# A change to a kernel

A Trainium2 kernel in raw Bass. Each change is traced through the code before it is run; then its result is given, and at the end why.

## The inputs

From the reference program:

~~~python
D_MODEL = 1024
BATCH = 1
SEQ = 512
DEPTH = 1
DEC_BATCH = 8
DEC_SEQ = 4
PAST_LEN = 256
PAGE_SIZE = 128
N_META = 16
EPS = 1e-6
D_FF = 2816
NH_M = 4
DH_M = D_MODEL // NH_M
D_M = NH_M * DH_M
CONV_W = 4
CHUNK_M = 64
NH_D = 8
DH_D = D_MODEL // (2 * NH_D)
DK_D = 2 * DH_D
DV_D = 2 * DH_D
D_D = NH_D * DV_D
ROT_DIM = DH_D // 4
ROPE_THETA = 500000.0
Q_BLOCK = 128
IN_WIDTHS = (D_M, D_M, NH_M, NH_M, NH_D * DK_D, NH_D * DK_D, D_D, D_MODEL, D_MODEL)
N_IN = sum(IN_WIDTHS)
kernel_name = "mlstm_diffattn_gated_hybrid_step"
~~~

The reference program's inputs, by name, type and shape:

~~~text
x_prompt: float32 [1, 512, 1024]
x_sample: float32 [8, 4, 1024]
cache_k: float32 [1, 20, 128, 8, 128]
cache_v: float32 [1, 20, 128, 8, 128]
page_table: int32 [8, 2]
state_C: float32 [1, 8, 4, 256, 256]
state_n: float32 [1, 8, 4, 256]
state_m: float32 [1, 8, 4]
state_conv: float32 [1, 8, 3, 1024]
meta_tokens: float32 [16, 1024]
ffn1_norm: float32 [1, 1024]
ffn1_w_gate: float32 [1, 1024, 2816]
ffn1_w_up: float32 [1, 1024, 2816]
ffn1_w_down: float32 [1, 2816, 1024]
mix_norm: float32 [1, 1024]
w_in: float32 [1, 1024, 7176]
conv_w: float32 [1, 4, 1024]
conv_b: float32 [1, 1024]
w_mq: float32 [1, 4, 256, 256]
w_mk: float32 [1, 4, 256, 256]
w_mv: float32 [1, 4, 256, 256]
b_igate: float32 [1, 4]
b_fgate: float32 [1, 4]
mlstm_norm: float32 [1, 4, 256]
lambda_q1: float32 [1, 64]
lambda_k1: float32 [1, 64]
lambda_q2: float32 [1, 64]
lambda_k2: float32 [1, 64]
subln: float32 [1, 128]
w_proj_a: float32 [1, 1024, 1024]
w_proj_b: float32 [1, 1024, 1024]
w_out: float32 [1, 1024, 1024]
ffn2_norm: float32 [1, 1024]
ffn2_w_gate: float32 [1, 1024, 2816]
ffn2_w_up: float32 [1, 1024, 2816]
ffn2_w_down: float32 [1, 2816, 1024]
final_norm: float32 [1024]
~~~

## The kernel

This version passes the check below. Parts that the changes do not touch are left out, as marked.

~~~python
from contextlib import ExitStack
import numpy as np
import concourse.bass as bass
from concourse import mybir
D = 1024
SEQ, NMETA, NB, DSEQ = 512, 16, 8, 4
PAST, PAGE = 256, 128
DFF = 2816
HM, DHM = 4, 256
HD, DHD = 8, 64
ROT, THETA = 16, 500000.0
EPS = 1e-6
LAMBDA_INIT = 0.2
NP_ = SEQ + NMETA
NS = NB * DSEQ
T = NP_ + NS
H2 = T // 2
DT = D // 128
FT = DFF // 128
KD = FT // 2
N_POOL = NB * (PAST // PAGE) * 5 // 4
OFF_XM, OFF_OM, OFF_GATE = 0, D, 2 * D
OFF_QKV = 2 * D + 2 * HM
OFF_GA = OFF_QKV + 3 * D
# ... lines 25 to 37 stand in the diff
C_M0 = C_SA + 16
C_M1 = C_M0 + 1
C_EPS = C_M1 + 1
# ... lines 41 to 46 left out
C_N = C_LNE + 1
# ... lines 48 to 53 left out
def constants():
# ... lines 55 to 64 left out
    pos = np.concatenate([np.arange(NP_), np.tile(PAST + np.arange(DSEQ), NB)]).astype(np.float32)
    freq = (np.float32(THETA) ** (-np.arange(half, dtype=np.float32) / np.float32(half))).astype(np.float32)
    ang = pos[None, :] * freq[:, None]
    c[:, C_COS:C_COS + T] = 1.0
    for base in (0, 64):
        for o in (0, half):
# ... lines 71 to 77 stand in the diff
    r = np.arange(128)
    w = np.full((128, 60), NEG)
    for k in range(DSEQ):
        w[:, 28 + k] = np.where(k <= r % DSEQ, 0.0, NEG)
    c[:, C_WM:C_WM + 60] = w
    own = r[r % 32 < 8]
    c[own, C_SA + (own // 32) * DSEQ + own % DSEQ] = 1.0
# ... lines 85 to 95 left out
def build(nc, ins, outs, const_ap):
# ... lines 97 to 103 left out
    with ctx:
        cursor = [16512]
        def at(name, shape, dt, offset=None):
            size = int(np.prod(shape[1:])) * 4
            if offset is None:
                offset = cursor[0]
                cursor[0] += (size + 31) // 32 * 32
            return nc.alloc_sbuf_tensor_at(name, shape, dt, offset=offset)
        X = at("X", [128, DT, T], f32)
        xn0 = cursor[0]
        xn_hi = at("xn_hi", [128, DT, T], f32r)
        xn_lo = at("xn_lo", [128, DT, T], f32r)
        slots = cursor[0]
# ... lines 117 to 120 left out
        con = at("con", [128, C_N], f32)
        ones = at("ones", [128, 128], f32)
# ... lines 123 to 125 left out
        rstd = at("rstd", [128, T], f32)
        small = at("small", [128, 64], f32)
        R = cursor[0]
# ... lines 129 to 140 left out
        RQ = R + EXT * DT * 4 + TB4
        E = at("E", [128, DT, EXT], f32, R)
        cc = at("cc", [128, DT, T], f32, R + EXT * DT * 4)
        qm = at("qm", [128, DT, T], f32, RQ)
        km = at("km", [128, DT, T], f32, RQ + TB4)
        RV = RQ + 2 * TB4
        vtok = at("vtok", [128, 6, D], f32, RV)
# ... lines 148 to 154 stand in the diff
        rn = at("rn", [128, T], f32, RW + 5 * T * 4 + 1792 + 64)
        REND = 229344
        acc = at("acc", [128, T], f32, RW + 2048)
        sq = at("sq", [128, T], f32, RW + 2048 + T * 4)
        rh = at("rh", [128, T], f32, RW + 2048 + 2 * T * 4)
        junk = at("junk", [112, 5, D], f32, R + FT * T * 4)
        dg = at("dg", [112, 5, 112], f32, RW + 2048 + 2 * T * 4)
        assert R + 2 * FT * T * 4 <= RW + 2048
        gw = at("gw", [128, DT, 36], f32, RQ)
        gw_hi = at("gw_hi", [128, DT, 36], f32r, RQ + 1152)
        gw_lo = at("gw_lo", [128, DT, 36], f32r, RQ + 2304)
        sconv = at("sconv", [24, D], f32, RQ + 4096)
        cvt = at("cvt", [128, DT, 27], f32, slots + 24576)
# ... lines 168 to 173 stand in the diff
        assert slots + 32768 + 1024 <= slots_end
        kwb = at("kwb", [128, 2, DHM], f32, R + 6 * D * 4)
        qs2 = at("qs2", [128, DT, 2, NS], f32, R + 6 * D * 4 + 2048)
        nst = at("nst", [NB, HM, DHM], f32, R + 6 * D * 4 + 4096)
        assert R + 6 * D * 4 + 8192 <= RQ
        cpo = rstd[:, 0:2 * DHM].rearrange("p (a k) -> p a k", a=2)
        iqs = tA[:, 0:256]
        npo = tA[:, 256:512]
        hm_hi = at("hm_hi", [128, DT, T], f32r, R)
# ... lines 183 to 189 stand in the diff
        assert HD * T <= 6 * D
        qkv = at("qkv", [128, 3 * DT, T], f32, R)
        assert R + 3 * TB4 <= RQ + TB4
        Pat = [at(f"Pat{i}", [128, 2, NP_], f32, R + 2 * TB4 + 2 * NP_ * 4 * i) for i in range(4)]
        q4 = at("q4", [128, HD, 32], f32, R + 2 * TB4 + 8 * NP_ * 4)
        assert 8 * NP_ * 4 + HD * 32 * 4 <= TB4
# ... lines 196 to 216 left out
        ps = ctx.enter_context(nc.psum_tensor("ps", [128, 8, 512], f32))
# ... lines 218 to 238 left out
        nqs = tB[:, 0:256].rearrange("p (i s) -> p i s", i=DT)
        inter = tB[:, 256:512].rearrange("p (i s) -> p i s", i=DT)
        ident = con[:, C_ID:C_ID + 128]
        def sem(name):
            return ctx.enter_context(nc.semaphore(name))
# ... lines 244 to 249 left out
        evac = [sem(f"evac{s}") for s in range(2)]
        tile_hi, tile_lo, om_prod = sem("tile_hi"), sem("tile_lo"), sem("om_prod")
# ... lines 252 to 264 left out
        def two_tiles(name, n, w, off, c0=0):
# ... lines 266 to 269 left out
        p_om = two_tiles("om", DT // 2, win, OFF_OM, NMETA)
# ... lines 271 to 273 left out
        p_a = Phase("pa", DT, DT, (win, ins["w_proj_a"][0]), 128, (OFF_GA, 0), c0=NMETA)
# ... lines 275 to 293 left out
        def split_hi(act, p, j, s):
            act.wait_ge(loaded[s], (j + p.before) * 16)
            act.wait_ge(mm_done[s], j + p.before)
            act.activation(w_hi[s][:, 0:p.nk, :], raw[s][:, 0:p.nk, :], ACT.Copy).then_inc(hi_done[s], 1)
        def split_lo(v, p, j, s):
            v.wait_ge(hi_done[s], j + p.before)
            v.tensor_tensor(w_lo[s][:, 0:p.nk, :], raw[s][:, 0:p.nk, :],
                            w_hi[s][:, 0:p.nk, :].bitcast(f32), ALU.subtract).then_inc(lo_done[s], 1)
        def first_product(pe, p, r, s, ks):
            pe.wait_ge(evac[s], p.ev0)
# ... lines 304 to 313 left out
        def product(pe, p, j, s, bank, x_hi, x_lo, k0=0, first=True, last=True, tiles=None, tile_at=None):
            pe.wait_ge(lo_done[s], j + (p.before + 1))
            for half in range(2):
                cols = slice(p.c0 + half * p.half, p.c0 + (half + 1) * p.half)
                for k in range(p.nk):
                    if tiles is not None and half == 0:
                        pe.wait_ge(tiles, k + 1 if tile_at is None else tile_at(k0 + k))
                    for a, (w, x) in enumerate(((w_hi, x_hi), (w_hi, x_lo), (w_lo, x_hi))):
                        mm = pe.matmul(ps[:, bank + half, 0:p.half], w[s][:, k, :], x[:, k0 + k, cols],
                                       start=first and k == 0 and a == 0,
                                       stop=last and k == p.nk - 1 and a == 2)
            mm.then_inc(mm_done[s], 1)
        def two(bank, p=up1):
# ... lines 327 to 337 left out
        def begin(eng, name):
            for s in (pe_stage, act_stage, dve_stage):
                eng.wait_ge(s, STAGES.index(name))
# ... lines 341 to 361 left out
        def ring_bank(n):
            return 2 * (n % 4)
# ... lines 364 to 395 left out
        stored = sem("stored")
        st_state = [sem(f"st_state{i}") for i in range(3)]
# ... lines 398 to 404 stand in the diff
        ss_ready, r0_ready, dg_ready = sem("ss_ready"), sem("r0_ready"), sem("dg_ready")
        lam_full, sx_full = sem("lam_full"), sem("sx_full")
# ... lines 407 to 420 left out
        iqs_ready, ib_full, ip_ready = sem("iqs_ready"), sem("ib_full"), sem("ip_ready")
        fill_full, fill_done = sem("fill_full"), sem("fill_done")
        bM_full, bM_ready, bm_full, bm_ready = sem("bM_full"), sem("bM_ready"), sem("bm_full"), sem("bm_ready")
        wt_ready, we_ready, om_gated = sem("wt_ready"), sem("we_ready"), sem("om_gated")
        sc_full, p_ready, num_full, sqh_ready = sem("sc_full"), sem("p_ready"), sem("num_full"), sem("sqh_ready")
        ssh_full, u_ready, ln_ready, fac_ready, hm_ready = (sem("ssh_full"), sem("u_ready"), sem("ln_ready"),
                                                            sem("fac_ready"), sem("hm_ready"))
# ... lines 428 to 435 left out
        osb_ready, ob_full, ob_ready = sem("osb_ready"), sem("ob_full"), sem("ob_ready")
        osq_ready, ofac_ready, on_ready, ohi_ready = sem("osq_ready"), sem("ofac_ready"), sem("on_ready"), sem("ohi_ready")
# ... lines 438 to 443 stand in the diff
                ITEMS.append((h, i))
                if h % 4 == 0 and i == 1:
# ... lines 446 to 458 left out
        def _(sp):
            xp = ins["x_prompt"][0]
            sp.dma_start(con[:, 0:128], const_ap[:, 0:128]).then_inc(in_id, 16)
# ... lines 462 to 474 left out
            sp.dma_start(con[:, 128:C_N], const_ap[:, 128:C_N]).then_inc(in_c, 16)
# ... lines 476 to 500 left out
            def load_state(n):
                h, b = pairs[n]
                quad = n // 4
                if quad >= 3:
                    sp.wait_ge(st_state[quad % 3], 64 * (quad // 3))
# ... lines 506 to 536 left out
            for n in range(len(pairs)):
                h, b = pairs[n]
                sp.wait_ge(c_new, n + 1)
                sp.dma_start(C_sample[0, b, h].rearrange("(v p) k -> p v k", p=128),
                             Cb[:, n % 12, :, :]).then_inc(st_state[n // 4 % 3], 16)
# ... lines 542 to 553 left out
            for i, quads in enumerate((3, 3, 2)):
                sp.wait_ge(st_state[i], 64 * quads)
# ... lines 556 to 607 left out
        def _(pe):
# ... lines 609 to 620 left out
            def first(p, r):
# ... lines 622 to 624 left out
            def up(p):
                def body(j, _q, _jn):
                    pe.wait_ge(evac[0], j + p.ev0)
                    product(pe, p, j, 0, 0, xn_hi, xn_lo)
                    pe.wait_ge(evac[1], j + p.ev0)
                    product(pe, p, j, 1, 2, xn_hi, xn_lo)
                loop(pe, p, body, first=1)
            def down_tile(p, u, j, e, tiles=None):
                at_ = None if tiles is None else lambda k: u.lo0 + k + 1
                pe.wait_ge(evac[e], j + p.ev0)
# ... lines 635 to 663 left out
            def pair(p, xs_, first=0):
                def body(j, _q, _jn):
                    for s in range(2):
                        pe.wait_ge(evac[s], j + p.ev0)
                        product(pe, p, j, s, 2 * s, *xs_[s])
                loop(pe, p, body, first=first)
            xn = (xn_hi, xn_lo)
# ... lines 671 to 679 left out
            transpose(ps[:, ring_bank(0), 0:G_N], vecs[:, :], G_N).then_inc(ring_full, 1)
# ... lines 681 to 715 left out
            pe.matmul(ps[:, 6, 0:1], ones[0:1, :], lam2[:, 2:3], start=True, stop=True).then_inc(lam_full, 1)
            pe.wait_ge(glo, 1)
            pe.wait_ge(rn_ready, 2)
            for half in range(2):
                cols = slice(half * H2, (half + 1) * H2)
                for k in range(DT):
                    for a, (w, x) in enumerate(((gw_hi, xn_hi), (gw_hi, xn_lo), (gw_lo, xn_hi))):
# ... lines 723 to 725 left out
            end(pe, pe_stage)
            begin(pe, "project")
# ... lines 728 to 740 stand in the diff
                ring_free(pe, pj("cv", 0))
                pe.wait_ge(cv_ready, 2)
                transpose8(pj("cv", 0), lambda i: cvt[:, i, :], 27)
            def gate_cols():
# ... lines 745 to 747 left out
                for blk, (t0, nt) in enumerate(BLOCKS):
                    for w, r in enumerate((1, 0)):
                        if blk == 5:
                            for c in range(4):
# ... lines 752 to 757 stand in the diff
                    mm = pe.matmul(ps[:, ring_bank(n) + 1, 32 * h:32 * h + 32],
                                   con[0:HM, C_SEL + 128 * h:C_SEL + 128 * h + 128], wrow, start=True, stop=True)
# ... lines 760 to 849 left out
            def back_q(n):
                pe.wait_ge(iqs_ready, n + 1)
                pe.wait_ge(fill_done, min(n + 1, 4))
                if n >= 1:
                    pe.wait_ge(ip_ready, n)
# ... lines 855 to 857 left out
            def fill(n):
                kind = FILLS[n]
                if n >= 1:
                    pe.wait_ge(ip_ready, n)
# ... lines 862 to 865 left out
                elif kind == "nf":
                    for blk in range(5):
                        nt = BLOCKS[blk][1]
                        for j in range(HM):
                            mm = pe.matmul(ps[32 * j:32 * j + 32, 7, 0:DHM], ones[0:nt, 0:32],
                                           ktok[0:nt, blk, DHM * j:DHM * j + DHM], start=blk == 0, stop=blk == 4,
                                           skip_group_check=True)
# ... lines 873 to 895 left out
                final_c(7, part)
            back_q(7)
# ... lines 898 to 904 stand in the diff
                    mm.then_inc(sc_full, 1)
# ... lines 906 to 915 stand in the diff
                for o in range(2):
                    for half in range(2):
                        mm = pe.matmul(ps[:, bank + half, 0:H2], ones[:, :], tC[:, o, half * H2:(half + 1) * H2],
                                       start=o == 0, stop=o == 1, skip_group_check=True)
                mm.then_inc(ssh_full, 1)
            def values(h):
# ... lines 922 to 943 stand in the diff
                                pe.wait_ge(den_ready, h)
                            else:
                                pe.wait_ge(c_fin, 8)
# ... lines 947 to 963 stand in the diff
                                      start=blk == 0, stop=True, skip_group_check=True)
                        q0 = max(t0, SPLIT)
# ... lines 966 to 971 stand in the diff
                values(h)
            pe.wait_ge(bm_ready, HM)
            pe.wait_ge(evac[0], p_om.ev0)
            product(pe, p_om, 0, 0, 0, xn_hi, xn_lo)
            pe.wait_ge(hm_ready, 2 * HM)
            squares_sum(HM - 1, 4)
            end(pe, pe_stage)
            pe.wait_ge(evac[1], p_om.ev0)
# ... lines 980 to 987 stand in the diff
            pair(p_kv, (xn, xn))
            end(pe, pe_stage)
            begin(pe, "rotary")
            n = first_job["rotary"]
            for kind, i in ROTARY:
# ... lines 993 to 1000 left out
                else:
                    t0, nt = BLOCKS[i]
# ... lines 1003 to 1008 left out
            def scores(g):
# ... lines 1010 to 1026 left out
                for m in range(2):
                    mm = pe.matmul(ps[:, b + m, q0:nk], ident_r[:, :], neg_r[:, :], start=False, stop=True,
                                   skip_group_check=True)
# ... lines 1030 to 1046 left out
            def output(g):
# ... lines 1048 to 1054 left out
                nq = 128
                if i == 3:
                    nq = 144
# ... lines 1058 to 1171 left out
        def _(act):
# ... lines 1173 to 1193 left out
            def gated(p, func, to_hi):
                act.activation(small[0:1, 60:61], con[0:1, 0:1], func)
                def body(j, q, jn):
# ... lines 1197 to 1200 left out
                    if to_hi is not None:
                        act.wait_ge(evac[1], j + (p.ev0 + 1))
# ... lines 1203 to 1255 left out
            def hi(i):
                x_done(act, i)
                copy(xn_hi[:, i, :], X[:, i, :], scale=gcol[:, G_FFN1 + i:G_FFN1 + i + 1]).then_inc(xhi_ready, 1)
# ... lines 1259 to 1285 left out
            act.activation(r0[:, 0:5], r0[:, 0:5], ACT.Ln, bias=con[0:112, C_EPS:C_EPS + 1], scale=1.0 / D).then_inc(rn_log, 1)
            act.wait_ge(rn_log, 1)
            act.activation(r0[:, 0:5], r0[:, 0:5], ACT.Exp, scale=-0.5).then_inc(r0_ready, 1)
# ... lines 1289 to 1294 left out
            act.activation(lam2[:, 0:2], lam2[:, 0:2], ACT.Exp).then_inc(lam_exp, 1)
# ... lines 1296 to 1310 left out
            begin(act, "project")
            act.wait_ge(row_arg, 1)
            act.activation(rows[:, 2, :], rows[:, 2, :], ACT.Exp).then_inc(row_fun, 1)
            act.wait_ge(row_fun, 1)
# ... lines 1315 to 1321 stand in the diff
                copy(tok((qm if kind == "q" else km)[:, i, :]), two(b), 1.0 if kind == "q" else DHM ** -0.5).then_inc(ring_act, 1)
            for blk in range(3):
                value_out(blk)
            act.wait_ge(row_arg, 2)
            act.activation(rows[:, 0, :], rows[:, 0, :], ACT.Exp).then_inc(row_fun, 1)
            act.activation(wrow, wrow, ACT.Exp).then_inc(row_fun, 1)
# ... lines 1328 to 1336 left out
            def c_out(n):
# ... lines 1338 to 1340 left out
                copy(cpo[:, n % 2, :], ps[:, 6, DHM:2 * DHM]).then_inc(c_fin, 1)
            act.wait_ge(stored, 64)
            for n in range(8):
# ... lines 1344 to 1353 left out
                copy(iqs, ps[:, 6, 0:DHM]).then_inc(iqs_ready, 1)
                if n < 2:
# ... lines 1356 to 1358 left out
                    else:
                        copy(npo, ps[:, 7, 0:DHM]).then_inc(fill_done, 1)
# ... lines 1361 to 1363 left out
            end(act, act_stage)
            def weights(h):
# ... lines 1366 to 1373 stand in the diff
                act.wait_ge(ln_ready, 1 if h0 == 0 else 2)
                act.activation(fac4[:, h0:h1, :], fac4[:, h0:h1, :], ACT.Exp, scale=-0.5).then_inc(fac_ready, 1)
# ... lines 1376 to 1379 left out
            for h in range(HM):
                act.wait_ge(bm_full, h + 1)
                act.activation(tok(rstd[:, :]), two(0), ACT.Exp, bias=con[:, C_LNE:C_LNE + 1], scale=2.0).then_inc(bm_ready, 1)
                if h + 1 < HM:
                    act.wait_ge(bM_full, h + 2)
                    copy(tok(tA[:, :]), two(0)).then_inc(bM_ready, 1)
# ... lines 1386 to 1391 stand in the diff
                    copy(qm[:, 2 * h + o, 0:SPLIT], ps[:, 2 + 2 * o, 0:SPLIT])
                    copy(qm[:, 2 * h + o, SPLIT:T], ps[:, 3 + 2 * o, 0:T - SPLIT]).then_inc(hm_ready, 1)
# ... lines 1394 to 1402 stand in the diff
            begin(act, "om")
            def om_body(j, q, jn):
                for s in range(2):
                    prepare(q, jn, s)
                    act.wait_ge(om_in, j * 2 + (s + 1))
                    act.activation(t2[s][:, NMETA:], t2[s][:, NMETA:], ACT.Sigmoid).then_inc(evac[s], 1)
                    act.wait_ge(om_prod, j * 2 + (s + 1))
                    copy(dyn(hm_hi, j * 2 + s, p_om), tok(t2[s], p_om)).then_inc(ohi_ready, 1)
# ... lines 1411 to 1414 left out
            act.wait_ge(mm_done[1], p_a.before + p_a.n)
# ... lines 1416 to 1419 left out
            copy(ident_r[:, :], ident).then_inc(mask_ready, 1)
            copy(neg_r[:, :], con[:, C_NEG:C_NEG + 128]).then_inc(mask_ready, 1)
# ... lines 1422 to 1478 left out
            for half in range(2):
# ... lines 1480 to 1483 left out
                for h in range(4 * half, 4 * half + 4):
                    bank = ring_wait(act, first_job["subln"] + h)
# ... lines 1486 to 1490 left out
            for h in range(HD):
                ring_done(act, first_job["subln"] + h)
                act.activation(ofac[:, h, :], ofac[:, h, :], ACT.Exp, scale=-0.5).then_inc(ofac_ready, 1)
# ... lines 1494 to 1501 left out
            for j in range(DT // 2):
                for s in range(2):
# ... lines 1504 to 1507 left out
                    act.wait_ge(evac[s], j + p_wo.ev0 + 1)
# ... lines 1509 to 1528 left out
        def _(v):
            steps = [0]
            def link(ins_):
                steps[0] += 1
                ins_.then_inc(dve_step, 1)
                v.wait_ge(dve_step, steps[0])
# ... lines 1535 to 1565 left out
            def down(p, r, each):
                def add(j, e):
                    i = 2 * j + e
                    v.wait_ge(mm_done[1], i + p.before + 1)
                    v.tensor_tensor(tok(t2[e], p), two(2 * e, p), tok(rh, p), ALU.mult).then_inc(evac[e], 1)
                    v.wait_ge(evac[e], j + p.ev0 + 1)
                    v.tensor_tensor(X[:, i, p.c0:], X[:, i, p.c0:], t2[e][:, p.c0:], ALU.add).then_inc(x_ready, 1)
# ... lines 1573 to 1585 left out
            for s in range(2):
                v.drain().then_inc(lo_done[s], 1)
                v.drain().then_inc(evac[s], 1)
            v.drain().then_inc(tile_lo, 1)
            v.memset(ones[:, :], 1.0).then_inc(ones_ready, 1)
# ... lines 1591 to 1597 left out
            def lo(i):
                x_done(v, i)
                v.wait_ge(xhi_ready, i + 1)
                v.scalar_tensor_tensor(xn_lo[:, i, :], X[:, i, :], gcol[:, G_FFN1 + i:G_FFN1 + i + 1],
                                       xn_hi[:, i, :].bitcast(f32), ALU.mult, ALU.subtract).then_inc(xlo_done, 1)
# ... lines 1603 to 1636 left out
            es = E[:, :, 3 + NP_:EXT].rearrange("p i (b s) -> p i b s", s=7)
# ... lines 1638 to 1647 left out
            for j in range(p_xm.n):
                for s in range(2):
# ... lines 1650 to 1653 left out
                    v.tensor_tensor(es[:, i, :, 3:7], ps[:, 2 * s + 1, NP_ - H2:H2].rearrange("p (b t) -> p b t", t=DSEQ),
                                    rn[:, NP_:T].rearrange("p (b t) -> p b t", t=DSEQ), ALU.mult).then_inc(evac[s], 1)
                    if j + 1 < p_xm.n:
                        split_lo(v, p_xm, j + 1, s)
                    v.wait_ge(evac[s], j + p_xm.ev0 + 1)
# ... lines 1659 to 1662 left out
                for i in (2 * j, 2 * j + 1):
                    conv(i, cc[:, i, NP_:T].rearrange("p (b t) -> p b t", t=DSEQ),
                         lambda k: es[:, i, :, k:k + DSEQ]).then_inc(conv_ready, 1)
# ... lines 1666 to 1677 left out
            def sam(x):
                return x[:, NP_:T].rearrange("p (b t) -> p b t", t=DSEQ)
            v.wait_ge(gates_read, 2)
            v.tensor_scalar(r[4], r[4], bgate[:, 0:1], None, ALU.add)
            link(v.tensor_scalar(r[0], r[0], bgate[:, 1:2], None, ALU.add))
# ... lines 1683 to 1688 stand in the diff
            v.tensor_copy(cvt[:, :, 0:3], E[:, :, NP_:NP_ + 3])
            v.tensor_copy(cvt[:, :, 3:27].rearrange("p i (b j) -> p i b j", j=3), es[:, :, :, 4:7]).then_inc(cv_ready, 1)
            link(v.memset(r[3], 1.0))
            v.memset(sam(r[3])[:, :, 0:1], 0.0)
            v.wait_ge(row_fun, 2)
            link(v.tensor_tensor(r[1], r[1], r[2], ALU.subtract))
# ... lines 1695 to 1703 left out
            v.tensor_copy(mout[:, 1:9], sam(r[3])[:, :, DSEQ - 1]).then_inc(m_ready, 1)
            v.tensor_scalar(r[2], r[4], -1.0, None, ALU.mult)
            v.tensor_tensor(wrow.rearrange("p (b t) -> p b t", t=DSEQ),
                            m0row.unsqueeze(2).to_broadcast([HM, NB, DSEQ]), sam(r[4]), ALU.subtract)
            v.tensor_scalar(r[0][:, 0:NP_], r[1][:, 0:NP_], r[4][:, NP_ - 1:NP_], None, ALU.subtract)
            v.tensor_tensor(sam(r[0]), sam(r[1]), sam(r[4])[:, :, DSEQ - 1:DSEQ].to_broadcast([HM, NB, DSEQ]),
                            ALU.subtract).then_inc(row_arg, 1)
            v.wait_ge(m_ready, 1)
            v.tensor_scalar(r[3], r[3], -1.0, None, ALU.mult)
# ... lines 1713 to 1719 stand in the diff
            ring_done(v, pj("g", 0))
            for blk, (t0, nt) in enumerate(BLOCKS):
                bank = ring_wait(v, pj("kt", blk))
                if blk == 4:
                    link(v.memset(ktok[:, 4, :], 0.0))
# ... lines 1725 to 1738 left out
            for k in range(2):
                v.tensor_tensor(qs2[:, :, k, :].rearrange("p (h k) s -> p h k s", k=2),
                                qm[:, :, NP_:T].rearrange("p (h k) s -> p h k s", k=2),
                                wbc.unsqueeze(2).to_broadcast([128, HM, 2, NS]), ALU.mult).then_inc(qs_ready, 1)
            def pick_q(n):
                h, r = n // 2, n % 2
                v.wait_ge(ib_full, n + 1)
                v.tensor_copy(inter[:, 2 * h:2 * h + 2, 16 * r:16 * r + 16].rearrange("p o (j t) -> p o j t", t=DSEQ),
                              ps[:, 7, 0:256].rearrange("p (o j c) -> p o j c", o=2, j=4)[:, :, :, 0:DSEQ]
                              ).then_inc(ip_ready, 1)
            ns_ = nst[:, :, :].rearrange("p h d -> p (h d)")
            for n in range(8):
                if n >= 1:
                    pick_q(n - 1)
                for m in range(4 * n, 4 * n + 4):
# ... lines 1754 to 1756 left out
                    v.scalar_tensor_tensor(st, st, wbc[:, h, DSEQ * b + DSEQ - 1:DSEQ * b + DSEQ], ps[:, 2 + m % 4, :],
                                           ALU.mult, ALU.add).then_inc(c_new, 1)
                if n + 2 < 8:
                    masked_k(n + 2)
                if n == 1:
                    v.wait_ge(in_sc, 48)
                    link(v.tensor_tensor(nst[:, :, :], nst[:, :, :], dec8.unsqueeze(2).to_broadcast([NB, HM, DHM]),
                                         ALU.mult))
# ... lines 1765 to 1774 stand in the diff
                    v.tensor_tensor(c, c, ps[0:NB, 7, :], ALU.add).then_inc(fill_done, 1)
# ... lines 1776 to 1800 stand in the diff
            def mean_square(h, bank):
                v.wait_ge(ssh_full, h + 1)
                v.scalar_tensor_tensor(tok(fac4[:, h, :]), two(bank), 1.0 / DHM, tok(rstd[:, :]),
                                       ALU.mult, ALU.add).then_inc(u_ready, 1)
            v.wait_ge(iq_full, 8)
            v.wait_ge(stored, 16 * 5)
            weight_arg(0)
            pick_q(7)
# ... lines 1809 to 1829 stand in the diff
            def om_body(j, q, jn):
                for s in range(2):
                    v.wait_ge(mm_done[s], j + (p_om.before + 1))
                    v.wait_ge(ohi_ready, j * 2 + s)
                    o = tok(t2[s], p_om)
                    v.tensor_tensor(o, two(2 * s, p_om), tok(rn, p_om), ALU.mult).then_inc(om_in, 1)
                    prepare(q, jn, s)
                    v.wait_ge(evac[s], j + (p_om.ev0 + 1))
# ... lines 1838 to 1840 left out
                    v.tensor_tensor(o, o, dyn(fac4, j, p_om), ALU.mult).then_inc(om_prod, 1)
                    v.wait_ge(ohi_ready, j * 2 + (s + 1))
                    v.tensor_tensor(dyn(hm_lo, j * 2 + s, p_om), o, dyn(hm_hi, j * 2 + s, p_om).bitcast(f32),
                                    ALU.subtract).then_inc(tile_lo, 1)
# ... lines 1845 to 1847 left out
            def a_body(j, q, jn):
                v.wait_ge(mm_done[0], j + (p_a.before + 1))
                v.wait_ge(evac[1], j + p_a.ev0)
                v.tensor_tensor(tok(tA, p_a), two(0, p_a), tok(rn, p_a), ALU.mult).then_inc(g_in, 1)
                prepare(q, jn, 0)
                v.wait_ge(evac[0], j + (p_a.ev0 + 1))
                v.wait_ge(mm_done[1], j + (p_a.before + 1))
                v.tensor_tensor(dyn(M, j, p_a), two(2, p_a), tok(tA, p_a), ALU.mult).then_inc(evac[1], 1)
                prepare(q, jn, 1)
            loop(v, p_a, a_body)
            v.wait_ge(mm_done[1], p_a.before + p_a.n)
            v.memset(qkv[:, 0:DT, 0:NMETA], 0.0)
            def q_body(j, q, jn):
                for s in range(2):
                    v.wait_ge(mm_done[s], j + (p_q.before + 1))
                    v.scalar_tensor_tensor(dyn(qkv, j * 2 + s, p_q), two(2 * s, p_q), DHD ** -0.5, tok(rn, p_q),
                                           ALU.mult, ALU.mult).then_inc(evac[s], 1)
                    prepare(q, jn, s)
            loop(v, p_q, q_body)
            def kv_body(j, q, jn):
                for s in range(2):
                    v.wait_ge(mm_done[s], j + (p_kv.before + 1))
                    v.tensor_tensor(dyn(qkv, j * 2 + (DT + s)), two(2 * s), tok(rn), ALU.mult).then_inc(evac[s], 1)
# ... lines 1871 to 1876 left out
            for n, (kind, i) in enumerate(ROTARY, first_job["rotary"]):
                if kind == "rope":
                    bank = ring_wait(v, n)
                    v.tensor_tensor(tok(t2[i % 2][:, :]), two(bank), tok(sin), ALU.mult).then_inc(ring_dve, 1)
                    link(v.tensor_tensor(qkv[:, i, :], qkv[:, i, :], cos, ALU.mult))
                    v.tensor_tensor(qkv[:, i, :], qkv[:, i, :], t2[i % 2][:, :], ALU.add).then_inc(rot_ready, 1)
            end(v, dve_stage)
            begin(v, "attend")
            def combine(g):
# ... lines 1886 to 1897 left out
                v.scalar_tensor_tensor(p[:, 0, 0:nk], p[:, 0, 0:nk], rinv[:, c:c + 1], p[:, 1, 0:nk],
                                       ALU.mult, ALU.add).then_inc(a_ready, 1)
# ... lines 1900 to 2060 left out
~~~

## The check

Each version is built for the chip and then run in the instruction-level simulator with its race detector on. The run must end, and the outputs must be finite and agree with the reference within bounds. A version can fail by a data race, a semaphore race, a deadlock, NaN or inf, wrong values, a read of memory that it has not written, or a refusal by the build. The simulator fills memory that was never written with NaN and refuses most reads of bytes that still belong to an earlier tile.

## Change 1, to the kernel above

~~~diff
--- before.py
+++ after.py
@@ -25,13 +25,14 @@
 OFF_GB = OFF_GA + D
 SPLIT = 256
 BLOCKS = [(0, 128), (128, 128), (256, 128), (384, 128), (512, 16), (NP_, NS)]
-WOFF = [0, 528, 928, 1200, 1344, 1360]
+WOFF = [0, 528, 928, 1200, 1344, 1392]
+TAIL = T - 512
 EXT = 3 + NP_ + NB * 7
 NEG = -1.0e30
 G_FFN1, G_MIX, G_FFN2, G_FINAL, G_CW, G_CB, G_ML, G_SUB, G_N = 0, 8, 16, 24, 32, 64, 72, 80, 81
 C_ID, C_CAUSAL, C_NEG, C_ROT = 0, 128, 256, 384
 C_BLK = 512
-C_BM = C_BLK + NS
+C_BM = C_BLK + TAIL
 C_SEL = C_BM + NB
 C_WM = C_SEL + HM * 128
 C_SA = C_WM + 60
@@ -71,7 +72,8 @@
             c[base + o:base + o + half, C_COS:C_COS + T] = np.cos(ang)
             c[base + o:base + o + half, C_SIN:C_SIN + T] = np.sin(ang)
     s = np.arange(NS)
-    c[0:NS, C_BLK:C_BLK + NS] = (s[:, None] // DSEQ == s[None, :] // DSEQ) & (s[:, None] <= s[None, :])
+    c[0:16, C_BLK:C_BLK + 16] = i[0:16, None] <= i[None, 0:16]
+    c[16:TAIL, C_BLK + 16:C_BLK + TAIL] = (s[:, None] // DSEQ == s[None, :] // DSEQ) & (s[:, None] <= s[None, :])
     c[0:NS, C_BM:C_BM + NB] = s[:, None] // DSEQ == np.arange(NB)[None, :]
     for h in range(HM):
         c[h, C_SEL + 128 * h:C_SEL + 128 * (h + 1)] = 1.0
@@ -148,7 +150,7 @@
         RW = RV + 6 * D * 4
         rows = at("rows", [HM, 5, T], f32, RW)
         ktok = at("ktok", [128, 6, D], f32, R)
-        P6 = [at(f"P6{i}", [128, 1392], f32, o) for i, o in enumerate((R + 6 * D * 4, slots + 3 * KD * 128 * 4))]
+        P6 = [at(f"P6{i}", [128, 1392], f32, o) for i, o in enumerate((R + 6 * D * 4, R + 2 * D * 4))]
         tC = at("tC", [128, 2, T], f32, R + 6 * D * 4 + 5568)
         small2 = at("small2", [128, 448], f32, RW + 5 * T * 4)
         page_sb = at("page_sb", [1, 16], i32, RW + 5 * T * 4 + 1792)
@@ -168,6 +170,7 @@
         cvo = at("cvo", [27, D], f32, slots + 24576 + 1024)
         xs4 = at("xs4", [128, DT, 4, NS], f32, slots + 24576 + 1024 + 4096)
         assert slots + 24576 + 1024 + 4096 + DT * 4 * NS * 4 <= slots_end
+        xv = rstd[:, 0:DT * TAIL].rearrange("p (i s) -> p i s", i=DT)
         Cb = at("Cb", [128, 12, 2, DHM], f32, slots)
         CT = at("CT", [128, 4, 2, DHM], f32, slots + 24576)
         nrow = at("nrow", [NS, DHM], f32, slots + 32768)
@@ -183,7 +186,7 @@
         hm_lo = at("hm_lo", [128, DT, T], f32r, R + TB4)
         M = at("M", [128, DT, T], f32, RQ + TB4)
         fac4 = at("fac4", [128, HM, T], f32, RQ + TB4)
-        nsq = at("nsq", [128, T], f32, slots + 5 * KD * 128 * 4)
+        nsq = at("nsq", [128, T], f32, R)
         tM = at("tM", [128, T], f32, R + 6 * D * 4 + 8192)
         assert R + 6 * D * 4 + 8192 + T * 4 <= RQ
         ofac = at("ofac", [128, HD, T], f32, RV)
@@ -398,7 +401,7 @@
         st_n = sem("st_n")
         st_k = [sem(f"st_k{i}") for i in range(2)]
         st_c = [sem(f"st_c{i}") for i in range(2)]
-        den_ready = sem("den_ready")
+        den_ready, inter_in = sem("den_ready"), sem("inter_in")
         ones_ready, lam_row, lam_exp, lam_neg = sem("ones_ready"), sem("lam_row"), sem("lam_exp"), sem("lam_neg")
         x_ready, sq_ready, acc_done = sem("x_ready"), sem("sq_ready"), sem("acc_done")
         xt_full, x_act, x_dve = sem("xt_full"), sem("x_act"), sem("x_dve")
@@ -438,6 +441,9 @@
         t2 = [tA, tB]
         FILLS = ("nT", "nf", "nn0", "nn1")
         C_PARTS = ((0,), (1,), (2,), (3, 4))
+        HBLOCKS = BLOCKS[0:4] + [(512, TAIL)]
+        def queries(blk):
+            return NP_ - HBLOCKS[blk][0] if blk < 4 else TAIL
         ITEMS = []
         for h in range(HD):
             for i in range(4):
@@ -728,13 +734,14 @@
             def values(blk):
                 n, (t0, nt) = pj("v", blk), BLOCKS[blk]
                 ring_free(pe, n)
-                if blk == 5:
+                if blk >= 4:
                     pe.wait_ge(cv_ready, 1)
                 for h in range(HM):
                     for k in range(2):
                         i = 2 * h + k
-                        x = E[:, i, 3 + t0:3 + t0 + nt] if blk < 5 else xs4[:, i, :, :].rearrange("p c s -> p (c s)")
-                        mm = pe.matmul(ps[0:nt if blk < 5 else 128, ring_bank(n) + h // 2, DHM * (h % 2):DHM * (h % 2) + DHM],
+                        x = (E[:, i, 3 + t0:3 + t0 + nt] if blk < 4 else xv[:, i, :] if blk == 4 else
+                             xs4[:, i, :, :].rearrange("p c s -> p (c s)"))
+                        mm = pe.matmul(ps[0:(128, 128, 128, 128, TAIL, 128)[blk], ring_bank(n) + h // 2, DHM * (h % 2):DHM * (h % 2) + DHM],
                                        x, mlw[:, 0, i, :], start=k == 0, stop=k == 1)
                 mm.then_inc(ring_full, 1)
             def conv_out():
@@ -752,6 +759,7 @@
                                 pe.matmul(ps[32 * c:32 * c + 32, ring_bank(n), 40 + 4 * w:44 + 4 * w], rows[:, r, NP_:T],
                                           con[0:HM, C_ID:C_ID + HM], start=True, stop=True)
                             continue
+                        nt = TAIL if blk == 4 else nt
                         transpose(ps[0:nt, ring_bank(n), 8 * blk + 4 * w:8 * blk + 4 * w + 4], rows[:, r, t0:t0 + nt], HM)
                 transpose(ps[0:NB, ring_bank(n), 64:68], wlast, HM)
                 for h in range(HM):
@@ -898,7 +906,7 @@
             end(pe, pe_stage)
             def scores(h):
                 def score(out, blk, q0, nq):
-                    t0, nt = BLOCKS[blk]
+                    t0, nt = HBLOCKS[blk]
                     for k in range(2):
                         mm = pe.matmul(out, km[:, 2 * h + k, t0:t0 + nt], qm[:, 2 * h + k, q0:q0 + nq],
                                        start=k == 0, stop=k == 1)
@@ -906,10 +914,9 @@
                 pe.wait_ge(bM_ready, h + 1)
                 score(ps[:, 0, 0:SPLIT], 0, 0, SPLIT)
                 score(ps[:, 1, 0:NP_ - SPLIT], 0, SPLIT, NP_ - SPLIT)
-                for blk in range(1, 6):
-                    t0, nt = BLOCKS[blk]
-                    nq = NP_ - t0 if blk < 5 else NS
-                    pe.wait_ge(p_ready, 7 * h + blk)
+                for blk in range(1, 5):
+                    (t0, nt), nq = HBLOCKS[blk], queries(blk)
+                    pe.wait_ge(p_ready, 6 * h + blk)
                     score(ps[0:nt, (blk + 1) % 2, 0:nq], blk, t0, nq)
             def squares_sum(h, bank):
                 pe.wait_ge(sqh_ready, h + 1)
@@ -922,22 +929,20 @@
                 P = P6[h % 2]
                 if h >= 1:
                     pe.wait_ge(hm_ready, 2 * h)
-                for blk, (t0, nt) in enumerate(BLOCKS):
-                    pe.wait_ge(p_ready, 7 * h + blk + 2)
+                for blk, (t0, nt) in enumerate(HBLOCKS):
+                    pe.wait_ge(p_ready, 6 * h + blk + 2)
                     if blk == 1 and h >= 1:
-                        pe.wait_ge(p_ready, 7 * h + 7)
+                        pe.wait_ge(p_ready, 6 * h + 6)
                         squares_sum(h - 1, 0)
                     if blk == 2:
                         if h >= 1:
                             pe.wait_ge(u_ready, h)
                         else:
-                            pe.wait_ge(p_ready, 7)
+                            pe.wait_ge(p_ready, 6)
                         spread(h, 3).then_inc(bm_full, 1)
                     if blk == 3 and h + 1 < HM:
                         pe.wait_ge(bm_ready, h + 1)
                         spread(h + 1, 2).then_inc(bM_full, 1)
-                    if blk == 5 and h == 0:
-                        pe.wait_ge(ip_ready, 8)
                     for o in range(3):
                         if blk == 0 and o == 2:
                             if h >= 1:
@@ -947,17 +952,9 @@
                                 pe.wait_ge(ip_ready, 8)
                         w = vtok[0:nt, blk, DHM * h + 128 * o:DHM * h + 128 * o + 128] if o < 2 else ones[0:nt, :]
                         b = 2 + 2 * o
-                        if blk == 5:
-                            out = ps[:, b + 1, NP_ - SPLIT:T - SPLIT]
-                            pe.matmul(out, w, P[0:nt, WOFF[5]:WOFF[5] + NS], start=False, stop=True,
-                                      skip_group_check=True)
-                            if o < 2:
-                                mm = pe.matmul(out, ident, inter[:, 2 * h + o, :], start=False, stop=True,
-                                               skip_group_check=True)
-                            else:
-                                for k in range(2):
-                                    mm = pe.matmul(out, ones[:, :], nqs[:, 2 * h + k, :], start=False, stop=k == 1,
-                                                   skip_group_check=True)
+                        if blk == 4:
+                            mm = pe.matmul(ps[:, b + 1, 512 - SPLIT:T - SPLIT], w, P[0:nt, WOFF[4]:WOFF[5]],
+                                           start=False, stop=True, skip_group_check=True)
                             continue
                         if t0 < SPLIT:
                             pe.matmul(ps[:, b, t0:SPLIT], w, P[0:nt, WOFF[blk]:WOFF[blk] + SPLIT - t0],
@@ -966,6 +963,8 @@
                         pe.matmul(ps[:, b + 1, q0 - SPLIT:NP_ - SPLIT], w,
                                   P[0:nt, WOFF[blk] + q0 - t0:WOFF[blk] + NP_ - t0],
                                   start=blk == 0, stop=True, skip_group_check=True)
+                mm = pe.matmul(ps[:, 7, NP_ - SPLIT:T - SPLIT], ones[:, :], nqs[:, 2 * h, :],
+                               start=False, stop=True, skip_group_check=True)
                 mm.then_inc(num_full, 1)
             for h in range(HM):
                 scores(h)
@@ -980,8 +979,11 @@
             product(pe, p_om, 0, 1, 2, xn_hi, xn_lo)
             pair(p_om, (xn, xn), first=1)
             end(pe, pe_stage)
-            begin(pe, "a_qkv")
-            pair(p_a, (xn, (hm_hi, hm_lo)))
+            pe.wait_ge(evac[0], p_a.ev0)
+            product(pe, p_a, 0, 0, 0, xn_hi, xn_lo)
+            pe.wait_ge(evac[1], p_a.ev0)
+            product(pe, p_a, 0, 1, 2, hm_hi, hm_lo, tiles=tile_lo, tile_at=lambda k: p_om.lo0 + k + 1)
+            pair(p_a, (xn, (hm_hi, hm_lo)), first=1)
             for s in range(2):
                 pe.wait_ge(evac[s], p_a.ev0 + p_a.n)
             pair(p_q, (xn, xn))
@@ -1315,7 +1317,7 @@
             act.activation(rows[:, 2, :], rows[:, 2, :], ACT.Ln, bias=1.0).then_inc(row_fun, 1)
             def value_out(blk):
                 b = ring_wait(act, pj("v", blk))
-                nt = BLOCKS[blk][1] if blk < 5 else 128
+                nt = (128, 128, 128, 128, TAIL, 128)[blk]
                 copy(vtok[0:nt, blk, :], wide(b, nt, D)).then_inc(ring_act, 1)
             def query_key_out(kind, i):
                 b = ring_wait(act, pj(kind, i))
@@ -1366,8 +1368,7 @@
                 P = P6[h % 2]
                 act.wait_ge(wt_ready, h + 1)
                 act.activation(P[:, 0:WOFF[4]], P[:, 0:WOFF[4]], ACT.Exp)
-                act.activation(P[0:16, WOFF[4]:WOFF[5]], P[0:16, WOFF[4]:WOFF[5]], ACT.Exp)
-                act.activation(P[0:NS, WOFF[5]:], P[0:NS, WOFF[5]:], ACT.Exp).then_inc(we_ready, 1)
+                act.activation(P[0:TAIL, WOFF[4]:], P[0:TAIL, WOFF[4]:], ACT.Exp).then_inc(we_ready, 1)
             def factors(h0, h1):
                 act.wait_ge(u_ready, h1)
                 act.activation(fac4[:, h0:h1, :], fac4[:, h0:h1, :], ACT.Ln).then_inc(ln_ready, 1)
@@ -1386,6 +1387,7 @@
                     weights(h + 1)
                 else:
                     split_hi(act, p_om, 0, 0)
+                    split_hi(act, p_om, 0, 1)
                     factors(0, h)
                 act.wait_ge(num_full, h + 1)
                 for o in range(2):
@@ -1394,9 +1396,7 @@
                 for half, (c0, c1) in enumerate(((0, SPLIT), (SPLIT, T))):
                     c = act.activation(nsq[:, c0:c1], ps[:, 6 + half, 0:c1 - c0], ACT.Square, scale=EPS ** 0.5)
                 c.then_inc(den_ready, 1)
-                if h == HM - 1:
-                    split_hi(act, p_om, 0, 1)
-                act.wait_ge(hm_ready, 2 * h + 2)
+                act.wait_ge(inter_in, h + 1)
                 act.activation(tC[:, :, :], qm[:, 2 * h:2 * h + 2, :], ACT.Square).then_inc(sqh_ready, 1)
             factors(HM - 1, HM)
             end(act, act_stage)
@@ -1683,6 +1683,8 @@
             link(v.tensor_scalar(r[1], r[0], 0.0, None, ALU.min))
             v.scalar_tensor_tensor(r[2], r[1], 2.0, r[0], ALU.mult, ALU.subtract).then_inc(row_arg, 1)
             v.memset(vtok[:, 4, :], 0.0)
+            v.tensor_copy(xv[:, :, 0:16], E[:, :, 3 + 512:3 + NP_])
+            v.tensor_copy(xv[:, :, 16:TAIL].rearrange("p i (b t) -> p i b t", t=DSEQ), es[:, :, :, 3:7])
             for k in range(4):
                 c = v.tensor_copy(xs4[:, :, k, :].rearrange("p i (b t) -> p i b t", t=DSEQ), es[:, :, :, 3:7])
             c.then_inc(cv_ready, 1)
@@ -1713,7 +1715,7 @@
             bank = ring_wait(v, pj("g", 0))
             a32 = small2[:, 0:48]
             v.tensor_copy(a32[:, 0:32], ps[:, bank, 0:32])
-            v.tensor_copy(a32[0:16, 32:40], ps[0:16, bank, 32:40])
+            v.tensor_copy(a32[0:TAIL, 32:40], ps[0:TAIL, bank, 32:40])
             v.tensor_copy(a32[:, 40:48], ps[:, bank, 40:48])
             v.tensor_copy(dec8, ps[0:NB, bank, 64:68])
             v.tensor_copy(small2[:, 80:208], ps[:, bank + 1, 0:128]).then_inc(ring_dve, 1)
@@ -1765,10 +1767,13 @@
                     v.wait_ge(fill_done, 1)
                     v.wait_ge(qs_ready, 2)
                     for h in range(HM):
-                        v.tensor_tensor(nqs[:, 2 * h:2 * h + 2, :].rearrange("p k (b t) -> p k b t", t=DSEQ),
+                        c = v.tensor_tensor(nqs[:, 2 * h:2 * h + 2, :].rearrange("p k (b t) -> p k b t", t=DSEQ),
                                         qs2[:, 2 * h:2 * h + 2, 0, :].rearrange("p k (b t) -> p k b t", t=DSEQ),
                                         nT.rearrange("p k (b h) -> p k b h", h=HM)[:, :, :, h:h + 1]
                                         .to_broadcast([128, 2, NB, DSEQ]), ALU.mult)
+                    link(c)
+                    np_ = nqs.rearrange("p (h k) s -> p h k s", k=2)
+                    v.tensor_tensor(np_[:, :, 0, :], np_[:, :, 0, :], np_[:, :, 1, :], ALU.add)
                 if n in (2, 3):
                     v.wait_ge(fill_full, n + 1)
                     c = ns_[:, 512 * (n - 2):512 * (n - 2) + 512]
@@ -1776,25 +1781,28 @@
             def weight_arg(h):
                 v.wait_ge(bM_ready, h + 1)
                 P, m = P6[h % 2], tA if h else tM
-                for blk, (t0, nt) in enumerate(BLOCKS):
-                    nq_ = NP_ - t0 if blk < 5 else NS
-                    c = v.tensor_scalar(P[0:nt, WOFF[blk]:WOFF[blk] + nq_], m[0:nt, t0:t0 + nq_],
+                for blk, (t0, nt) in enumerate(HBLOCKS):
+                    c = v.tensor_scalar(P[0:nt, WOFF[blk]:WOFF[blk + 1]], m[0:nt, t0:t0 + queries(blk)],
                                         acol[0:nt, blk, 0, h:h + 1], 0.0, ALU.add, ALU.min)
                 c.then_inc(wt_ready, 1)
             def masks(h):
                 v.wait_ge(we_ready, h + 1)
-                for blk, (t0, nt) in enumerate(BLOCKS):
-                    mask = con[0:nt, C_CAUSAL:C_CAUSAL + nt] if blk < 5 else con[0:NS, C_BLK:C_BLK + NS]
+                for blk, (t0, nt) in enumerate(HBLOCKS):
+                    mask = con[0:nt, C_CAUSAL:C_CAUSAL + nt] if blk < 4 else con[0:nt, C_BLK:C_BLK + nt]
                     d = P6[h % 2][0:nt, WOFF[blk]:WOFF[blk] + nt]
                     c = v.tensor_tensor(d, d, mask, ALU.mult)
                 link(c)
             def weighted(h, n):
                 blk = max(n - 1, 0)
-                t0, nt = BLOCKS[blk]
-                c0, nq_ = ((0, SPLIT), (SPLIT, NP_ - SPLIT))[n] if n < 2 else (0, NP_ - t0 if blk < 5 else NS)
+                t0, nt = HBLOCKS[blk]
+                c0, nq_ = ((0, SPLIT), (SPLIT, NP_ - SPLIT))[n] if n < 2 else (0, queries(blk))
                 p = P6[h % 2][0:nt, WOFF[blk] + c0:WOFF[blk] + c0 + nq_]
-                v.wait_ge(sc_full, 7 * h + n + 1)
+                v.wait_ge(sc_full, 6 * h + n + 1)
                 v.tensor_tensor(p, ps[0:nt, n % 2, 0:nq_], p, ALU.mult).then_inc(p_ready, 1)
+            def add_inter(h):
+                v.wait_ge(hm_ready, 2 * h + 2)
+                q = qm[:, 2 * h:2 * h + 2, NP_:T]
+                v.tensor_tensor(q, q, inter[:, 2 * h:2 * h + 2, :], ALU.add).then_inc(inter_in, 1)
             def denominator(h):
                 v.wait_ge(den_ready, h + 1)
                 link(v.tensor_tensor(rstd[:, :], rstd[:, :], nsq[:, :], ALU.max))
@@ -1809,21 +1817,22 @@
             end(v, dve_stage)
             masks(0)
             for h in range(HM):
-                for n in range(7):
+                for n in range(6):
                     weighted(h, n)
+                    if h >= 1 and n == 1:
+                        add_inter(h - 1)
                     if h >= 1 and n == 3:
                         denominator(h - 1)
                 if h >= 1:
                     mean_square(h - 1, 0)
                 if h + 1 < HM:
-                    if h == 0:
-                        v.wait_ge(st_state[2], 128)
                     weight_arg(h + 1)
                     masks(h + 1)
                 else:
                     split_lo(v, p_om, 0, 0)
+                    split_lo(v, p_om, 0, 1)
+            add_inter(HM - 1)
             denominator(HM - 1)
-            split_lo(v, p_om, 0, 1)
             mean_square(HM - 1, 4)
             end(v, dve_stage)
             begin(v, "om")
~~~

### Trace

1. Hunks in order.
   - WOFF becomes [0,528,928,1200,1344,1392]; TAIL = 560-512 = 48; C_BLK widens from 32 to 48 columns, so `con` grows by 64 bytes.
   - The mask constant has a 16x16 and a 32x32 part.
   - P6[1] moves to R+8192, `xv` is laid over `rstd`, and `nsq` moves to R.
   - Semaphore `inter_in`, HBLOCKS and `queries` are new.
   - Project stage: values(4) has 48 rows from `xv`; gate transposes for blk 4 have 48 rows.
   - Heads stage: 6 scores per head instead of 7, `inter` leaves PE for DVE `add_inter`, and nqs is folded over k.
   - PE drops `begin(pe, "a_qkv")` and opens p_a by hand with `tile_lo` waits.
   - ACT and DVE split both om weight tiles before the last head ends.
   - The wait on st_state[2] goes.

2. Shapes. queries gives 528, 400, 272, 144, 48; partial sums are 528, 928, 1200, 1344, 1392, which is WOFF. P6 is 1392 wide. `weight_arg` writes P[0:48,1344:1392] and ACT's Exp reads P[0:TAIL, WOFF[4]:], the same bytes. Blocks 0 to 3 fill all 128 rows of columns 0:1344. No unwritten read here.

3. Mask. Rows 0:16 by columns 0:16 are causal; rows 16:48 by columns 16:48 are the old block mask; cross parts must be 0, since sample queries take their past through the state. Could a cross weight be inf before masking? `0.0, ALU.add, ALU.min` caps the argument at 0, so Exp is at most 1 and the product with 0 is 0. The name `i` in constants comes from lines left out. `con` grows by 64 bytes; the total cannot be formed because lines 117 to 120 and 123 to 125 are left out.

4. `xv`. DVE writes xv[:, :, 0:16] from E columns 515:531 (tokens 512..527) and 16:48 from es[...,3:7]; 8*48 = 384 columns fit in 560. Both copies precede the copy that carries `c.then_inc(cv_ready, 1)`, and VectorE is strict FIFO by the Trainium skill's "TensorE: Matmul & The Clock Gate" page. PE waits `if blk >= 4: pe.wait_ge(cv_ready, 1)`. The alias `cpo` also lies on rstd; `c_out` writes it in the state part, after ACT has drained values(4) through `ring_wait`. The printed lines show no other rstd user in project.

5. Does waiting on cv_ready at blk 4 close a cycle? DVE reaches that increment after gates_read and row_arg, before `ring_wait(v, pj("g", 0))`, so no ring job of DVE stands before it. The wait also orders `memset(vtok[:, 4, :])` ahead of value_out(4).

6. vtok rows 16:48 of block 4 are now nonzero. Would the prompt state sum pick them up? `link(v.memset(ktok[:, 4, :], 0.0))` zeroes the key rows before the 16-row write, so a 128-row product adds 0; the printed `nf` fill uses nt = 16 anyway. Gate columns: PE writes ps[0:48, bank, 32:40], DVE copies a32[0:TAIL, 32:40]; acol rows 16:48 hold tokens 528..559 as needed.

7. New P6[1] spans R+8192..R+13760, in ktok blocks 2 and 3; nsq spans R..R+2240, in block 0. The two are disjoint, and P6[0] begins at R+24576. Can PE still be reading ktok? weight_arg(1) waits bM_ready 2, which follows bM_full 2 from `spread(h + 1, 2)`, issued after final_c(7) on PE; matmuls complete in order. nsq is first written after num_full 1, later still. The removed st_state wait guarded Cb entries 8 to 10, which P6[1] no longer covers.

8. nsq reuse: denominator(h-1) runs at n == 3 of head h; ACT overwrites nsq only after num_full h+1, which needs p_ready 6h+6, later on DVE. Closed.

9. Score counts. Head 0: n=0 in bank 0, n=1 in bank 1, blk 1..4 in banks 0,1,0,1. PE waits p_ready 1,2,3,4 before them. `weighted` uses n % 2 and sc_full n+1: n=5 is blk 4, bank 1. Head 2: sc_full 13..18, PE waits 13..16, values waits 14..18. Head 3: up to 24. squares_sum(h-1,0) waits p_ready 6h+6, so both banks are read out. Head 0's spread waits 6, later ones u_ready h, after mean_square has read banks 0 and 1.

10. PSUM accumulation. Blk 0 writes columns 0:272 of bank b+1 with start. Blk 4 writes 256:304, width 48, start=False. Does mixing written and unwritten columns hurt? By the Trainium skill's "PSUM — Partial Sum Buffer", a matmul without first_mm adds where the bit is set and overwrites where clear, element by element: 256:272 add, 272:304 overwrite. The quadrants are all four for each write. The closing matmul adds nqs to bank 7 columns 272:304, after blk 4 set them.

11. nqs. Four products, then `link(c)`, then slice 0 += slice 1; exact in-place fp32. Only index 2*h is read. PE reads after `pe.wait_ge(ip_ready, 8)` at blk 0, o == 2 of head 0, and pick_q(7) comes later on DVE than the sum. The removed ip_ready wait at blk 5 is therefore covered; PE no longer reads inter.

12. add_inter(h-1) waits hm_ready 2h, both ACT copies of head h-1. ACT then waits inter_in h before Square. Cycle? DVE needs sc_full 6h+2 from scores(h), which needs bM_ready h+1, given by ACT before its num_full wait in head h-1; masks(h) needs we_ready h+1, also earlier. No cycle. Last trip: inter_in 4 follows hm_ready 8, which needs num_full 4. The new qm columns are not read by scores of other heads.

13. Early om splits. ACT split_hi(…,1) now precedes `act.wait_ge(num_full, 4)`. PE for head 3 needs bm_ready 4, issued before the splits, so num_full 4 does not depend on them. The load into raw[1] is in lines left out; a wait there on num_full would still clear. DVE's split_lo pair comes after all six weighted calls and mean_square(2). P6[1] and nsq have left the slots, so neither is overwritten. w_lo takes nk = 8 tiles, 4096 bytes.

14. PE without begin. Product(p_a,0,0) writes banks 0/1 after evac[0] reaches p_a.ev0, so om's last read of them is over, and xn is unchanged. Product s=1 needs hm_hi and hm_lo: tile k waits `p_om.lo0 + k + 1`; DVE increments tile_lo in order 2j+s, each after ohi_ready, so hi is covered too. k=0 takes the first, k=7 the eighth; half 1 follows all waits. The value of lo0 is set in lines left out, but down_tile uses `u.lo0 + k + 1` in the same form. DVE and ACT still finish om without needing PE beyond mm_done of om, so no cycle. p_a tiles j=1.. start after all eight waits. M overlays fac4, but both are DVE accesses, and DVE waits `ohi_ready` after each read of fac4.

15. Weighing. No printed line gives a failure. The riskiest access is the early read of hm_hi/hm_lo in p_a, closed by the tile_lo wait together with `v.wait_ge(ohi_ready, j * 2 + (s + 1))`. Next is P6[1] over ktok, closed by bM_ready 2. Open remainders are 64 bytes of `con`, lo0, and the load of raw[1]. The forecast is a pass.

Verdict before the run: it passes the check (chance of passing: 79 in 100).

### Result

The version passed the check. It also gave the right result on a Trainium2 chip.

## Why change 1 passed

A near version failed with a data race:

~~~text
RaceCondition: Single-core race (core 0)
WRITE(w_lo1_57) without proper synchronization with prior op WRITE(nsq_111) which is Activation instruction #291, but this WRITE is only synchronized with Activation instructions through #290.
Prior Instruction I-8510 : ACT Activation out=[dt.float32@nsq_111_set:[[560, 128], [1, 256]]] in=[dt.float32@ps_set+3072:[[4096, 128], [1, 256]], 0, 0.001, 0] func=ActivationFunctionType.Square 
[cut]
~~~

From that version to this one:

~~~diff
--- before.py
+++ after.py
@@ -151,5 +151,5 @@
         rows = at("rows", [HM, 5, T], f32, RW)
         ktok = at("ktok", [128, 6, D], f32, R)
-        P6 = [at(f"P6{i}", [128, 1392], f32, o) for i, o in enumerate((R + 6 * D * 4, slots + 3 * KD * 128 * 4))]
+        P6 = [at(f"P6{i}", [128, 1392], f32, o) for i, o in enumerate((R + 6 * D * 4, R + 2 * D * 4))]
         tC = at("tC", [128, 2, T], f32, R + 6 * D * 4 + 5568)
         small2 = at("small2", [128, 448], f32, RW + 5 * T * 4)
@@ -187,5 +187,5 @@
         M = at("M", [128, DT, T], f32, RQ + TB4)
         fac4 = at("fac4", [128, HM, T], f32, RQ + TB4)
-        nsq = at("nsq", [128, T], f32, slots + 5 * KD * 128 * 4)
+        nsq = at("nsq", [128, T], f32, R)
         tM = at("tM", [128, T], f32, R + 6 * D * 4 + 8192)
         assert R + 6 * D * 4 + 8192 + T * 4 <= RQ
@@ -1388,4 +1388,5 @@
                 else:
                     split_hi(act, p_om, 0, 0)
+                    split_hi(act, p_om, 0, 1)
                     factors(0, h)
                 act.wait_ge(num_full, h + 1)
@@ -1393,6 +1394,4 @@
                     copy(qm[:, 2 * h + o, 0:SPLIT], ps[:, 2 + 2 * o, 0:SPLIT])
                     copy(qm[:, 2 * h + o, SPLIT:T], ps[:, 3 + 2 * o, 0:T - SPLIT]).then_inc(hm_ready, 1)
-                if h == HM - 1:
-                    split_hi(act, p_om, 0, 1)
                 for half, (c0, c1) in enumerate(((0, SPLIT), (SPLIT, T))):
                     c = act.activation(nsq[:, c0:c1], ps[:, 6 + half, 0:c1 - c0], ACT.Square, scale=EPS ** 0.5)
@@ -1828,12 +1827,10 @@
                     mean_square(h - 1, 0)
                 if h + 1 < HM:
-                    if h == 0:
-                        v.wait_ge(st_state[2], 128)
                     weight_arg(h + 1)
                     masks(h + 1)
                 else:
                     split_lo(v, p_om, 0, 0)
+                    split_lo(v, p_om, 0, 1)
             add_inter(HM - 1)
-            split_lo(v, p_om, 0, 1)
             denominator(HM - 1)
             mean_square(HM - 1, 4)
~~~

The easiest place to break was the early split of the second om weight tile, because scratch had shared the weight slots. The near version kept `nsq` at `slots + 5 * KD * 128 * 4`. Its ACT ran `split_hi(act, p_om, 0, 1)` just before the two Squares into `nsq`, and its DVE ran `split_lo(v, p_om, 0, 1)` before `denominator(HM - 1)`. `split_lo` waits only for `hi_done`, so it covered ACT up to the split, and `den_ready` came too late. The message names this pair: WRITE(w_lo1_57) against WRITE(nsq_111), instruction #291, with order only through #290. That #290 is the split is likely.

The kernel before change 1 had the same overlap. There `split_hi` followed `c.then_inc(den_ready, 1)` and `split_lo` followed `denominator(HM - 1)`, so the order held.

This version removes the overlap: `nsq = at("nsq", [128, T], f32, R)`. `P6[1]` also leaves the slots for R+8192, so the split can precede `act.wait_ge(num_full, h + 1)` although PE may still be reading `P6[1]`. The new homes lie in `ktok`, whose PE readers end before `bM_full` 2. Later `hm_hi` at R is written only after `om_prod`, which DVE signals after `denominator`. The rule, from the message, is that two writes to the same bytes by different engines need a wait covering the earlier one.

The trace in hindsight. The forecast was right. Step 13 decided it: "P6[1] and nsq have left the slots, so neither is overwritten"; steps 7 and 8 cleared the new places. Step 14 is false in "both are DVE accesses": ACT also writes `fac4`, in `factors` (Ln and Exp); M is safe because those writes come before the om reads of `fac4`, and DVE waits `ohi_ready` after each of these reads. Step 13 is false in "PE for head 3 needs bm_ready 4": the `bm_ready` wait inside `values` is made only for `h + 1 < HM`, and PE waits `pe.wait_ge(bm_ready, HM)` after `num_full` 4 is issued; its conclusion, that `num_full` 4 does not depend on the splits, still holds. The closing step ranked the `tile_lo` read above the slot overlap, and no step checked `hm_hi` at R over `nsq` and `P6[1]`. The pass settles for this run the doubts on the size of `con`, on `lo0` and on the load of raw[1], all resting on left-out lines, as did the name `i` in the mask.

To carry over. When a weight-slot split is moved ahead of a wait, list every scratch buffer laid over those slots, and check that its last write and read are covered by the waits still in front of the split, or that it has moved out.
